# A change to a kernel

A Trainium2 kernel in raw Bass. Each change is traced through the code before it is run; then its result is given, and at the end why.

## The inputs

From the reference program:

~~~python
D_MODEL = 1024
BATCH = 1
SEQ = 512
DEPTH = 2
PLE_DIM = 256
HEAD_DIM = 64
ROPE_THETA = 10000.0
Q_BLOCK = 128
NEG = -1e30
BIG = 1e30
EPS = 1e-6
H_A = 8
W_A = H_A * HEAD_DIM
FORGET_BIAS_MEAN = 4.0
H_B = 8
G_B = 2
W_B = H_B * HEAD_DIM
KV_B = G_B * HEAD_DIM
L_CMP = 32
CMP_STRIDE = 16
CMP_HIDDEN = 256
L_SEL = 64
TOP_N = 16
SEL_Q_BLOCK = 64
WINDOW = 512
H_C = 4
DH_C = HEAD_DIM
W_C = H_C * 2 * DH_C
N_BRANCH = 3
SPLIT_SIZES = (W_A, W_A, W_A, H_A, W_A,
               W_B, KV_B, KV_B, KV_B, KV_B, KV_B, KV_B, 3 * H_B, W_B,
               2 * H_C * DH_C, 2 * H_C * DH_C, W_C, W_C,
               N_BRANCH * D_MODEL)
N_IN = sum(SPLIT_SIZES)
kernel_name = 'hybrid_fox_nsa_diff_gated_merge'
_drawn_inputs = setup_inputs
def setup_inputs(seed: int = 0) -> dict:
    key = jax.random.key(seed)
    ks = jax.random.split(key, 24)
    f32 = jnp.float32
    def nrm(k, shape, scale):
        return jax.random.normal(k, shape, f32) * scale
    x = nrm(ks[0], (BATCH, SEQ, D_MODEL), 1.0)
    p = nrm(ks[1], (DEPTH, BATCH, SEQ, PLE_DIM), 1.0)
    offset = jax.random.randint(ks[2], (BATCH, 1), 0, 1024, dtype=jnp.int32)
    positions = offset + jnp.arange(SEQ, dtype=jnp.int32)[None, :]
    return {
        'x': x,
        'p': p,
        'positions': positions,
        'norm_g': 1.0 + nrm(ks[3], (DEPTH, D_MODEL), 0.02),
        'w_in': nrm(ks[4], (DEPTH, D_MODEL, N_IN), D_MODEL ** -0.5),
        'b_forget': FORGET_BIAS_MEAN + nrm(ks[5], (DEPTH, H_A), 0.5),
        'cmp_pe_k': nrm(ks[6], (DEPTH, L_CMP, HEAD_DIM), 0.1),
        'cmp_w1_k': nrm(ks[7], (DEPTH, L_CMP * HEAD_DIM, CMP_HIDDEN), (L_CMP * HEAD_DIM) ** -0.5),
        'cmp_b1_k': nrm(ks[8], (DEPTH, CMP_HIDDEN), 0.01),
        'cmp_w2_k': nrm(ks[9], (DEPTH, CMP_HIDDEN, HEAD_DIM), CMP_HIDDEN ** -0.5),
        'cmp_pe_v': nrm(ks[10], (DEPTH, L_CMP, HEAD_DIM), 0.1),
        'cmp_w1_v': nrm(ks[11], (DEPTH, L_CMP * HEAD_DIM, CMP_HIDDEN), (L_CMP * HEAD_DIM) ** -0.5),
        'cmp_b1_v': nrm(ks[12], (DEPTH, CMP_HIDDEN), 0.01),
        'cmp_w2_v': nrm(ks[13], (DEPTH, CMP_HIDDEN, HEAD_DIM), CMP_HIDDEN ** -0.5),
        'diff_lam': nrm(ks[14], (DEPTH, 4, DH_C), 0.1),
        'diff_subln_g': 1.0 + nrm(ks[15], (DEPTH, 2 * DH_C), 0.02),
        'w_br_a': nrm(ks[16], (DEPTH, W_A, D_MODEL), W_A ** -0.5),
        'w_br_b': nrm(ks[17], (DEPTH, W_B, D_MODEL), W_B ** -0.5),
        'w_br_c': nrm(ks[18], (DEPTH, W_C, D_MODEL), W_C ** -0.5),
        'w_out': nrm(ks[19], (DEPTH, D_MODEL, D_MODEL), D_MODEL ** -0.5),
        'w_ple': nrm(ks[20], (DEPTH, PLE_DIM, D_MODEL), PLE_DIM ** -0.5),
        'w_ple_gate': nrm(ks[21], (DEPTH, D_MODEL, D_MODEL), D_MODEL ** -0.5),
        'final_g': 1.0 + nrm(ks[22], (D_MODEL,), 0.02),
    }
def setup_inputs(seed=0):
    import zlib
    import numpy as np
    out = dict(_drawn_inputs(seed))
    spreads = {}
    factors = {'norm_g': 4.647,
     'b_forget': 2.827,
     'cmp_pe_k': 8.0,
     'cmp_w1_k': 3.285,
     'cmp_b1_k': 8.0,
     'cmp_w2_k': 3.374,
     'cmp_pe_v': 4.86,
     'cmp_b1_v': 23.221,
     'diff_subln_g': 8.0,
     'final_g': 7.97}
    for name, (base, spread) in spreads.items():
        noise = np.random.default_rng([zlib.crc32(name.encode()), seed]).standard_normal(out[name].shape)
        drawn = base * np.exp(spread * noise) if base else spread * noise
        out[name] = __import__('jax').numpy.asarray(drawn.astype(out[name].dtype))
    for name, factor in factors.items():
        out[name] = (out[name] * factor).astype(out[name].dtype)
    return out
~~~

## The kernel

This version passes the check below. Parts that the changes do not touch are left out, as marked.

~~~python
from contextlib import ExitStack
import numpy as np
import concourse.bass as bass
from concourse import mybir
ALU = mybir.AluOpType
ACT = mybir.ActivationFunctionType
AX = mybir.AxisListType
F32 = mybir.dt.float32
F32R = mybir.dt.float32r
BF16 = mybir.dt.bfloat16
I32 = mybir.dt.int32
P = 128
HD = 64
# ... lines 14 to 23 left out
RAW = 4
SPL = 2
NP_ = 4
# ... lines 27 to 32 left out
    return "ABC"[u // 4]
def dense_tiles():
    st = {-1: [("va", 0), ("va", 1), ("va", 2), ("va", 3), ("fg", 0), ("qa", 0), ("ka", 0), ("qa", 1)]}
# ... lines 36 to 42 stand in the diff
    st[7] = [("qc", 0), ("zb", 3), ("kc", 0), ("mga", 6), ("bra", 6), ("mga", 7), ("bra", 7)]
    st[8] = [("qc", 1), ("mgb", 0), ("kc", 1), ("zc", 0), ("brb", 0), ("mgb", 1), ("brb", 1)]
    st[9] = [("qc", 2), ("mgb", 2), ("kc", 2), ("zc", 1), ("brb", 2), ("mgb", 3), ("brb", 3)]
    st[10] = [("qc", 3), ("mgb", 4), ("kc", 3), ("zc", 2), ("brb", 4), ("mgb", 5), ("brb", 5)]
    st[11] = [("mgb", 6), ("brb", 6), ("mgb", 7), ("brb", 7), ("zc", 3), ("mgc", 0), ("mgc", 1)]
    return st
KT = {"bra": 4, "brb": 4, "brc": 4, "ple": 2}
ROTATED = ("qb", "ksb", "kwb", "qc", "kc")
# ... lines 51 to 56 left out
    return 4 if kind in ("w1k", "w1v") else kt(kind)
def evac_first(tiles, t):
    return tiles[t][0] in ROTATED + VALUES and t + 1 < len(tiles) and kt(tiles[t + 1][0]) == 8 \
        and tiles[t + 1][0] not in ("w1k", "w1v")
class Count:
    def __init__(self):
        self.order = {}
    def add(self, key):
        assert key not in self.order, key
        self.order[key] = len(self.order) + 1
    def after(self, key):
        return self.order[key]
    def __len__(self):
        return len(self.order)
def make_schedule(NQ):
    stages = dense_tiles()
    tiles = []
# ... lines 74 to 92 left out
    follow = []
# ... lines 94 to 102 left out
    def emit_group(g):
        t, k = g
        items.append(("mm", t, k))
        kind = tiles[t][0]
        step_follow()
# ... lines 108 to 115 stand in the diff
                follow.extend([[3, ("lf1", t)], [7, ("gates", t)], [9, ("lf2", t)]])
            if kind == "brb" and tiles[t][1] == 7:
                for u in range(8, 11):
                    follow.append([1 + u - 8, ("YS", u)])
            if kind in ("kcb", "vcb"):
                follow.extend([[1, ("half", t)], [2, ("flat", t)], [5, ("flatlo", t)]])
            if kind == "w1k" and tiles[t][1] == 3:
                follow.extend([[12, ("ht", t)], [16, ("kcmp", t)]])
            if kind == "w1v" and tiles[t][1] == 3:
# ... lines 125 to 131 left out
    for s in range(UNITS):
        groups = list(dense_groups(s))
        rs = [r for r, x in enumerate(rows) if x[0] == s]
# ... lines 135 to 137 left out
        for t, _ in groups:
# ... lines 139 to 209 left out
def hybrid_trunk(nc, x, p, positions, norm_g, w_in, b_forget, cmp_pe_k, cmp_w1_k, cmp_b1_k, cmp_w2_k,
                 cmp_pe_v, cmp_w1_v, cmp_b1_v, cmp_w2_v, diff_lam, diff_subln_g,
                 w_br_a, w_br_b, w_br_c, w_out, w_ple, w_ple_gate, final_g, rope_consts, layer_consts, out):
    _, S, D = x.shape
# ... lines 214 to 220 left out
    tiles, rows, prob_rows, items = make_schedule(NQ)
# ... lines 222 to 224 left out
    T3 = T2 + 2 * NM
    assert NM % 4 == 0
# ... lines 227 to 233 stand in the diff
            kind, n, _ = tiles[it[1]]
            if kind in ACT_EVAC:
                act_evac.add(it[1])
            if kind in DVE_EVAC:
                dve_evac.add(it[1])
            if kind in ROTATED:
# ... lines 240 to 247 stand in the diff
            (pt_act if it[1] % 2 and branch(prob_rows[it[1]][0]) == "B" else pt_dve).add(it[1])
        elif it[0] == "YS":
            ysplit.add(it[1])
    DA0 = NM
    rows_before = {}
    for r, x_ in enumerate(rows):
        rows_before.setdefault(x_[0], r)
    th_slot, n_th = {}, 0
    for t, (kind, n, _) in enumerate(tiles):
        if kind in ("fg", "za", "zb", "zc", "mga", "mgb", "mgc"):
# ... lines 258 to 263 left out
    for k, x_ in enumerate(prob_rows):
# ... lines 265 to 273 left out
    def sources(L, kind, n):
# ... lines 275 to 278 left out
        if kind in ("qb", "zb"):
            return [(slice(0, P), slice(HD * g, HD * g + HD), w_cols(L, w_in, COL[kind] + 256 * g + HD * n, HD, 8))
                    for g in range(2)]
        if kind in ("w1k", "w1v"):
            w = cmp_w1_k if kind == "w1k" else cmp_w1_v
            src = w[bass.ds(L, 1), n * 512:(n + 1) * 512, :]
            return [(slice(0, P), slice(0, HIDDEN), src.rearrange("a (k p) n -> p (a k) n", p=P))]
        if kind in ("mga", "mgb", "mgc"):
# ... lines 287 to 291 left out
        if kind in ("bra", "brc"):
# ... lines 293 to 301 left out
    for t, (kind, n, _) in enumerate(tiles):
# ... lines 303 to 305 left out
    with ctx:
        def sb(name, shape, dt=F32):
            return ctx.enter_context(nc.sbuf_tensor(name, shape, dt))
# ... lines 309 to 311 left out
        def sem(name):
            s = ctx.enter_context(nc.semaphore(name))
            sems.append(s)
            return s
        xT = sb("xT", [P, NM, S])
        acc = sb("acc", [P, NM, S])
        h_hi = sb("h_hi", [P, NM, S], F32R)
        h_lo = sb("h_lo", [P, NM, S], F32R)
# ... lines 320 to 333 stand in the diff
        x1_lo = part(NM, NM).rearrange("p (m s) -> p m s", m=NM)
        y_hi = sb("y_hi", [P, 4, S], F32R)
        y_lo = sb("y_lo", [P, 4, S], F32R)
        y_f = sb("y_f", [P, 4, S])
        v_ac = sb("v_ac", [P, NQ, 512])
        v_b = sb("v_b", [P, NQ, 256])
        probs = sb("probs", [P, NP_, S])
        pT = sb("pT", [P, 2, S])
        zs = sb("zs", [P, S])
# ... lines 343 to 352 stand in the diff
        ssum = zs
        ident = sb("ident", [P, P])
        ones = sb("ones", [P, 1])
        maskb = sb("maskb", [P, S], BF16)
# ... lines 357 to 363 stand in the diff
        w2v = y_f[:, 1, 384:512].rearrange("p (a c) -> p a c", a=2)
        bfor = sb("bfor", [8, 1])
        lconst = sb("lconst", [P, 2])
        rconst = sb("rconst", [P, 2])
        lams = sb("lams", [P, 8])
        gsc = sb("gsc", [P, 1])
# ... lines 370 to 375 stand in the diff
        pcT = sb("pcT", [P, 2, P])
        cmx = sb("cmx", [P, 2 * NQ])
        nmax = sb("nmax", [P, 8])
        sums = sb("sums", [P, 2, NQ, 6])
# ... lines 380 to 386 stand in the diff
        msq = sb("msq", [P, 4, NQ])
        halfs = sb("halfs", [P, NQ])
        sqj = cs_[:].rearrange("p i h c -> p (i h c)")[:, 0:P]
        lamr = tmp[:, 0:4 * HD]
        hacc = tmp[0:2 * C32, 0:HIDDEN]
        b1 = {"w1k": qf[0:2 * C32, 0:HIDDEN], "w1v": pcT[0:2 * C32].rearrange("p g q -> p (g q)")}
# ... lines 393 to 396 left out
        Sc = [bank("S0"), bank("S1")]
# ... lines 398 to 401 left out
        def f(ap):
            return ap.bitcast(F32)
        i_ld, i_const, i_pe, i_dve, i_act = (sem(n) for n in ("i_ld", "i_const", "i_pe", "i_dve", "i_act"))
# ... lines 405 to 411 left out
        tile_of = {x_[:2]: t for t, x_ in enumerate(tiles)}
        names = ("par2_ld h_hi_s h_lo_s act_hi dve_lo pe_dense act_evac dve_evac dve_chain sw_ld pool_rot dve_rm "
# ... lines 414 to 421 stand in the diff
        o_xg, o_tr, o_ev, o_nrm, o_sum, o_ms, o_pow, o_new, o_sd, o_sa = (sem(n) for n in (
            "o_xg", "o_tr", "o_ev", "o_nrm", "o_sum", "o_ms", "o_pow", "o_new", "o_sd", "o_sa"))
# ... lines 424 to 430 left out
        def pt_wait(M, eng, k):
# ... lines 432 to 453 left out
            return ("gate", "ple")[(t - T2) % 2]
        def landed_at(t):
# ... lines 456 to 468 stand in the diff
                rows_ = [(norm_g.rearrange("a (m p) -> (a m) p", p=P), 0, PAR_PK),
                         (cmp_pe_k.rearrange("a (m two) d -> (a m) (two d)", two=2), PAR_PK, 16 * DEPTH),
# ... lines 471 to 473 left out
                def x_part(j):
                    cols = slice(j * D // XQ, (j + 1) * D // XQ)
                    sp.dma_start(x_tok[:, :, cols], x.rearrange("a (t p) d -> p (a t) d", p=P)[:, :, cols]).then_inc(i_x[j], 16)
                x_part(0)
                for src, r, n in rows_:
                    sp.dma_start(prow[r:r + n, :], src).then_inc(i_par, 16)
                for L in range(DEPTH):
                    M, raw_ld = MM[L], raw_lds[L]
                    def load(L, kind, n, t):
                        for ps, cs, src in sources(L, kind, n):
                            width = HIDDEN if kind in ("w1k", "w1v") else P
                            dst = raw[ps, ring(L, t, RAW), 0:kt(kind) * P].rearrange("p (k n) -> p k n", n=width)[:, :, cs]
# ... lines 486 to 522 left out
                    for dst, src in small:
                        sp.dma_start(dst, src).then_inc(M["par2_ld"], 16)
                    for t in range(RAW, 6):
                        static_load(t)
                    for it in items:
                        if it[0] == "end" and tiles[it[1]][0] in ROTATED:
                            n = rots.after(it[1])
# ... lines 530 to 540 stand in the diff
                        static_load(t)
                for i in range(NQ):
                    sp.wait_ge(o_sa if i % 2 else o_sd, i // 2 + 1)
                    sp.dma_start(out.rearrange("a (t p) d -> p (a t) d", p=P)[:, i, :], x_tok[:, i, :]).then_inc(o_st[i % 2], 16)
                for j in range(2):
                    sp.wait_ge(o_st[j], 32)
            @block.gpsimd
            def _(pool):
                pool.memset(ident[:], 0.0).then_inc(i_const, 1)
                pool.wait_ge(i_const, 1)
                pool.affine_select(out=ident[:], in_=ident[:], compare_op=ALU.not_equal, fill=1.0, base=0,
                                   pattern=[[-1, P]], channel_multiplier=1).then_inc(i_const, 1)
                pool.memset(ones[:], 1.0).then_inc(i_const, 1)
                pool.memset(maskb[:], 0.0).then_inc(i_const, 1)
                pool.memset(cmask[:], 0.0).then_inc(i_const, 1)
# ... lines 556 to 563 stand in the diff
                                   pattern=[[P, NQ], [-CS, C32]], channel_multiplier=1).then_inc(i_const, 1)
# ... lines 565 to 571 stand in the diff
                    pool.memset(flat, 0.0).then_inc(M["zero_s"], 1)
                    pool.wait_ge(M["nm_s"], L + 1)
                    pool.tensor_tensor(nrm[:, 2, :], nrm[:, 1, :], halfs[:], ALU.pow).then_inc(M["npow_s"], 1)
                    for it in items:
                        if it[0] == "swap":
                            n = rots.after(it[1])
# ... lines 578 to 589 stand in the diff
                    pool.wait_ge(M["dve_merge"], 1)
                    pool.memset(ssum[:], 0.0).then_inc(M["pool_sum"], 1)
                    for m in range(NM - last):
# ... lines 593 to 598 left out
            def _(pe):
                pe.wait_ge(i_const, 3)
# ... lines 601 to 614 left out
                for L in range(DEPTH):
# ... lines 616 to 619 left out
                    def dense(kind, t, k, step=None):
# ... lines 621 to 624 left out
                        last = k == kt(kind) - 1
# ... lines 626 to 632 left out
                    def hidden(n, t, k):
                        cs = slice(k * HIDDEN, (k + 1) * HIDDEN)
                        o = Dn[ring(L, t, 2)][:, 0:HIDDEN]
                        sl, m, last = ring(L, t, SPL), 4 * n + k, k == 3
# ... lines 637 to 660 left out
                    for it in items:
                        what = it[0]
                        if what == "mm":
                            t, k = it[1:]
                            kind, n, _ = tiles[t]
# ... lines 666 to 731 left out
                            pe.wait_ge(M["act_evac"], act_evac.after(tile_of[("qb", u - 4)]))
# ... lines 733 to 743 left out
                        elif what == "S":
                            r = it[1]
                            u, i, m, _ = rows[r]
                            b = u % 2
                            if i == 0:
                                if m == "a":
                                    pe.wait_ge(M["dve_evac"], dve_evac.after(tile_of[("ka", u)]))
# ... lines 751 to 777 stand in the diff
                            if m == "c":
                                pe.wait_ge(M["dve_comb"], NQ * (u - 8) + i + 1)
# ... lines 780 to 783 left out
                            src = probs[:, (r - 1 if m == "c" else r) % NP_, :]
# ... lines 785 to 787 left out
                        elif what == "V":
                            k = it[1]
                            u, i, m, h, r, last = prob_rows[k]
# ... lines 791 to 802 left out
                            else:
                                bi = 1 if m == "sel" else 2
                                c0 = (bi - 1) * P + HD * h
# ... lines 806 to 909 left out
            def _(act):
                A = act.activation
                act.wait_ge(i_const, 3)
                A(nrm[:, 3, 0:1], ones[:], ACT.Square).then_inc(i_act, 1)
                for L in range(DEPTH):
                    M, raw_ld, last_layer = MM[L], raw_lds[L], L == DEPTH - 1
                    def hi(t, i=None, k=8, parts=(0, 1)):
# ... lines 917 to 926 left out
                        for h in parts:
                            half = slice(h * n // 2, (h + 1) * n // 2)
# ... lines 929 to 953 left out
                    for it in items:
                        what = it[0]
                        if what == "mm" and it[1] == HEAD - 1:
                            k = it[2]
                            act.wait_ge(M["xn_s"], NM * L + k + 1)
                            if k < NM - 1:
                                act.wait_ge(M["va_step"], (NM - 1) * L + k + 1)
                            else:
                                act.wait_ge(M["pe_dense"], HEAD)
# ... lines 963 to 969 stand in the diff
                            kind, n, s = tiles[t]
                            D = Dn[ring(L, t, 2)]
# ... lines 972 to 974 left out
                            if kind in ACT_EVAC:
                                act.wait_ge(M["pe_dense"], t + 1)
                            if kind in ("fg", "za", "zb", "zc", "mga", "mgb", "mgc"):
                                c = len(th_free)
                                if c == 0:
                                    act.wait_ge(M["h2_lo_s"], NM * (L + 1))
# ... lines 981 to 987 left out
                                    th_free.append((M["dve_evac"], dve_evac.after(tile_of[("br" + kind[2], n)])))
                                else:
                                    th_free.append((M["dve_evac"], DE0 + n + 1))
                                A(th[:, c % 2, :], D[:], ACT.Tanh, scale=0.5).then_inc(M["act_evac"], 1)
                            if kind in ("qa", "ka"):
                                if n >= 2:
                                    act.wait_ge(M["pe_s"], rows_before[n - 1])
                                dst = (q_hi if kind == "qa" else k_hi)[n % 2]
                                A(dst, D[:], ACT.Copy, scale=QSCALE if kind == "qa" else 1.0).then_inc(M["act_evac"], 1)
# ... lines 997 to 1004 stand in the diff
                                A(dst[:], D[:], ACT.Copy, scale=QSCALE if kind[0] == "q" else 1.0).then_inc(M["act_evac"], 1)
                            if kind in VALUES:
                                if last_vt is not None:
                                    act.wait_ge(M["pe_misc"], misc.after(("vt", last_vt)))
                                last_vt = t
                                A(vT, D[:], ACT.Copy).then_inc(M["act_evac"], 1)
                            if kind in ("w1k", "w1v") and n == 3:
                                act.wait_ge(M["dve_evac"], dve_evac.after(t))
                                A(hth, hacc, ACT.Tanh, scale=0.5).then_inc(M["act_hid"], 1)
                            if late_hi:
                                hi(t + 2)
                        elif what == "flat":
                            t = it[1]
                            act.wait_ge(M["dve_evac"], dve_evac.after(t))
                            if tiles[t][0] == "vcb":
                                act.wait_ge(M["pe_dense"], tile_of[("w1k", 3)] + 1)
                            A(flat_hi, flat, ACT.Copy).then_inc(M["act_flat"], 1)
                        elif what == "lf1":
                            act.wait_ge(M["lf_s"], L + 1)
                            A(lf[:, 2, :], lf[:, 1, :], ACT.Exp, scale=-1.0).then_inc(M["act_lf"], 1)
                            act.wait_ge(M["lam_s"], L + 1)
                            A(lams[:, 2:4], lams[:, 0:2], ACT.Exp).then_inc(M["act_lam"], 1)
                            act.wait_ge(M["act_lf"], 1)
                            A(lf[:, 3, :], lf[:, 2, :], ACT.Ln, bias=1.0).then_inc(M["act_lf"], 1)
# ... lines 1029 to 1039 stand in the diff
                                n = (i + 1) * P
                                c = {"a": 0, "c": 0, "sel": 2, "win": 4}[m] + h
                                act.wait_ge(M["dve_max"], r + 1)
                                A(probs[:, r % NP_, 0:n], probs[:, r % NP_, 0:n], ACT.Exp, scale=-1.0,
                                  bias=nmax[:, r % 8:r % 8 + 1], accum_out=sums[:, u % 2, i, c:c + 1]).then_inc(M["act_exp"], 1)
                        elif what == "T" and it[1] in pt_act.order:
                            copy_pt(M, act, it[1])
                        elif what == "cs":
                            act.wait_ge(M["cs_s"], it[1] - 3)
                            if it[1] > 4:
                                act.wait_ge(M["pe_misc"], misc.after(("ct", it[1] - 1)))
# ... lines 1051 to 1062 left out
                                act.wait_ge(M["pe_dense"], tile_of[(("bra", "brb")[u // 4 - 1], NM - 1)] + 1)
# ... lines 1064 to 1106 left out
                    def next_hi(t, parts):
# ... lines 1108 to 1110 left out
                        for h in parts:
                            half = slice(h * n // 2, (h + 1) * n // 2)
                            A(w_hi[:, ring(L + 1, t, SPL), half], raw[:, ring(L + 1, t, RAW), half], ACT.Copy).then_inc(MM[L + 1]["act_hi"], 1)
                    for m in range(NM):
# ... lines 1115 to 1122 left out
                        if not last_layer:
                            A(h_hi[:, m, :], xT[:, m, :], ACT.Copy, scale=gain(L + 1, m)).then_inc(MM[L + 1]["h_hi_s"], 1)
                        act.wait_ge(M["pool_sum"], max(m, 1))
                        A(probs[:, m % 2, :], xT[:, m, :], ACT.Square).then_inc(M["act_sq"], 1)
                        if last_layer:
                            if m >= 2:
                                act.wait_ge(o_tr, m - 1)
                            A(probs[:, 2 + m % 2, :], xT[:, m, :], ACT.Copy, scale=par[:, PAR_FIN + m:PAR_FIN + m + 1]).then_inc(o_xg, 1)
                act.wait_ge(o_new, 4)
                act.wait_ge(o_ev, NM)
                for i in range(1, NQ, 2):
# ... lines 1134 to 1140 stand in the diff
                    def link(ins):
                        nonlocal chained
                        chained += 1
                        ins.then_inc(M["dve_chain"], 1)
                        dve.wait_ge(M["dve_chain"], chained)
                    TT, STT, TS, RED = dve.tensor_tensor, dve.scalar_tensor_tensor, dve.tensor_scalar, dve.tensor_reduce
                    def lo(t, i=None, k=8):
                        sl, n = ring(L, t, SPL), (kt(kind_of(t)) if i is None else k) * P
                        for h, half in enumerate((slice(0, n // 2), slice(n // 2, n))):
                            dve.wait_ge(M["act_hi"], 2 * t + 1 + h if i is None else i * 8 + (2 * t + 1 + h))
                            TT(w_lo[:, sl, half], raw[:, ring(L, t, RAW), half], f(w_hi[:, sl, half]), ALU.subtract).then_inc(M["dve_lo"], 1)
# ... lines 1152 to 1191 left out
                    if L == 0:
# ... lines 1193 to 1196 left out
                        def angle_step(n):
# ... lines 1198 to 1205 left out
                            elif n == 2:
                                ins = TS(rs[:], rx[:], 1.0 / (2 * np.pi), MAGIC, ALU.mult, ALU.add)
                            elif n == 3:
                                ins = TS(rs[:], rs[:], MAGIC, None, ALU.subtract)
                            elif n < 7:
                                ins = STT(rx[:], rs[:], -(c1, c2, c3)[n - 4], rx[:], ALU.mult, ALU.add)
# ... lines 1212 to 1222 stand in the diff
                            ins.then_inc(i_ang, 1)
                    def blocks(t, g):
                        p0 = (PAR_PK if tiles[t][0] == "kcb" else PAR_PV) + 16 * L
                        tok = Dn[ring(L, t, 2)][HD * g:HD * g + HD, :].rearrange("p (c s) -> p s c", s=CS)
                        for par_ in range(2):
                            ps = slice(HD * par_, HD * par_ + HD)
# ... lines 1229 to 1234 left out
                    for it in items:
# ... lines 1236 to 1239 left out
                            dve.wait_ge(M["act_flat"], 1 if tiles[it[1]][0] == "kcb" else 2)
# ... lines 1241 to 1257 left out
                        elif what == "end":
# ... lines 1259 to 1269 left out
                            if kind == "fg":
                                dve.wait_ge(M["par2_ld"], 128)
                                TS(lf[:, 0, :], Db[0:8, :], bfor[:, 0:1], None, ALU.add).then_inc(done, 1)
                                dve.wait_ge(done, dve_evac.after(t))
                                link(TS(lf[:, 1, :], lf[:, 0, :], -1.0, None, ALU.mult))
                                TT(lf[:, 1, :], lf[:, 1, :], lf[:, 0, :], ALU.max).then_inc(M["lf_s"], 1)
                                lv = lamr.rearrange("p (a two d) -> p a two d", a=2, two=2)
                                link(TT(tmp[:, 2 * P:3 * P].rearrange("p (a d) -> p a d", a=2), lv[:, :, 0, :], lv[:, :, 1, :], ALU.mult))
                                RED(lams[:, 0:2], tmp[:, 2 * P:3 * P].rearrange("p (a d) -> p a d", a=2), AX.X, ALU.add).then_inc(M["lam_s"], 1)
                            elif kind in ("qa", "ka"):
                                src, dst = (q_hi, q_lo) if kind == "qa" else (k_hi, k_lo)
                                STT(dst[n % 2], Db[:], QSCALE if kind == "qa" else 1.0, f(src[n % 2]),
                                    ALU.mult, ALU.subtract).then_inc(done, 1)
# ... lines 1283 to 1294 stand in the diff
                                else:
                                    dve.wait_ge(M["zero_s"], L + 1)
                                blocks(t, 0)
                            elif kind in ("w1k", "w1v"):
                                if n == 0 and kind == "w1v":
                                    dve.wait_ge(M["pe_misc"], misc.after(("ht", tile_of[("w1k", 3)])))
                                if n:
                                    dve.wait_ge(done, dve_evac.after(tile_of[(kind, n - 1)]))
# ... lines 1303 to 1307 left out
                            elif kind in ("bra", "brb"):
                                first = kind == "bra"
                                dst = acc[:, n, :] if first else rt[:]
                                dve.wait_ge(M["act_evac"], act_evac.after(tile_of[("mg" + kind[2], n)]))
# ... lines 1312 to 1337 left out
                        elif what == "vt":
                            t = it[1]
                            kind, n, s = tiles[t]
                            dst = v_b[:, :, P * (kind == "vwb"):P * (kind == "vwb") + P] if kind[0:2] in ("vs", "vw") else v_ac[:, :, n * P:(n + 1) * P]
# ... lines 1342 to 1349 left out
                        elif what == "ht":
                            dve.wait_ge(M["pe_misc"], misc.after(it))
# ... lines 1352 to 1354 left out
                        elif what == "kcmp":
                            dve.wait_ge(M["pe_misc"], misc.after(it))
                            for g in range(2):
                                ps = slice(HD * g, HD * g + HD)
                                ins = TS(kcmpT[ps, C32 * g:C32 * g + C32], Mb[ps, C32 * g:C32 * g + C32], 0.5, None, ALU.mult)
# ... lines 1360 to 1379 stand in the diff
                                dve.wait_ge(M["pe_s"], r + 1)
                                if r >= 8:
# ... lines 1382 to 1384 left out
                                dve.tensor_tensor_reduce(probs[:, r % NP_, 0:n], Sc[r % 2][:, 0:n], maskb[:, S - n:S],
                                                         -1.0, 3.0e38, ALU.add, ALU.min,
                                                         nmax[:, r % 8:r % 8 + 1]).then_inc(M["dve_max"], 1)
                        elif what == "T" and it[1] in pt_dve.order:
                            copy_pt(M, dve, it[1])
                        elif what == "CB":
                            r = it[1]
                            u, i, _, _ = rows[r]
# ... lines 1393 to 1574 left out
def kernel(**inputs):
# ... lines 1576 to 1581 left out
    half = HD // 2
# ... lines 1583 to 1587 left out
    for name in _INS + ["rope_consts", "layer_consts"]:
# ... lines 1589 to 1591 left out
        args.append(nc.dram_tensor(f"in_{name}_dram", a.shape, _mybir.dt.from_np(a.dtype), kind="ExternalInput").ap())
    args.append(nc.dram_tensor("out_dram", inputs["x"].shape, F32, kind="ExternalOutput").ap())
# ... lines 1594 to 1596 left out
~~~

## The check

Each version is built for the chip and then run in the instruction-level simulator with its race detector on. The run must end, and the outputs must be finite and agree with the reference within bounds. A version can fail by a data race, a semaphore race, a deadlock, NaN or inf, wrong values, a read of memory that it has not written, or a refusal by the build. The simulator fills memory that was never written with NaN and refuses most reads of bytes that still belong to an earlier tile.

## Change 1, to the kernel above

~~~diff
--- before.py
+++ after.py
@@ -36,7 +36,7 @@
     st[0] = [("kcb", 0), ("ka", 1), ("za", 0), ("w1k", 0)]
     st[1] = [("qa", 2), ("ka", 2), ("w1k", 1), ("ksb", 0), ("w1k", 2), ("za", 1)]
     st[2] = [("qa", 3), ("w1k", 3), ("ka", 3), ("za", 2), ("vcb", 0)]
-    st[3] = [("qb", 0), ("w1v", 0), ("kwb", 0), ("w1v", 1), ("za", 3), ("w1v", 2), ("vsb", 0), ("w1v", 3), ("vwb", 0)]
+    st[3] = [("qb", 0), ("w1v", 0), ("vsb", 0), ("w1v", 1), ("kwb", 0), ("w1v", 2), ("za", 3), ("w1v", 3), ("vwb", 0)]
     st[4] = [("qb", 1), ("vc", 0), ("zb", 0), ("mga", 0), ("bra", 0), ("mga", 1), ("bra", 1)]
     st[5] = [("qb", 2), ("vc", 1), ("zb", 1), ("mga", 2), ("bra", 2), ("mga", 3), ("bra", 3)]
     st[6] = [("qb", 3), ("vc", 2), ("zb", 2), ("vc", 3), ("mga", 4), ("bra", 4), ("mga", 5), ("bra", 5)]
@@ -108,8 +108,10 @@
         if k == steps(kind) - 1:
             items.append(("end", t))
             if kind in ROTATED:
-                follow.append([8, ("swap", t)])
-                follow.append([11, ("rot", t)])
+                at = 11 if tiles[t][2] < 4 else 9
+                follow.append([at - 3, ("swap", t)])
+                follow.append([at, ("rot", t)])
+                follow.append([17 if kind == "kwb" else at + 1, ("put", t)])
             if kind in VALUES:
                 follow.append([5, ("vt", t)])
             if kind == "fg":
@@ -227,7 +229,7 @@
     assert all(kind == "va" for kind, _, _ in tiles[:HEAD])
     PAR_PK, PAR_PV, PAR_SUB, PAR_FIN = NM * DEPTH, (NM + 16) * DEPTH, (NM + 32) * DEPTH, (NM + 33) * DEPTH
     PAR = PAR_FIN + NM
-    act_evac, dve_evac, rots, qk_ready, misc = Count(), Count(), Count(), Count(), Count()
+    act_evac, dve_evac, rots, placed, misc = Count(), Count(), Count(), Count(), Count()
     pt_act, pt_dve, ysplit, hids = Count(), Count(), Count(), Count()
     for it in items:
         if it[0] == "end":
@@ -240,8 +242,8 @@
                 rots.add(it[1])
             if kind in ("w1k", "w1v") and n == 3:
                 hids.add(kind)
-        elif it[0] == "rot":
-            qk_ready.add(tiles[it[1]][:2])
+        elif it[0] == "put":
+            placed.add(tiles[it[1]][:2])
         elif it[0] in ("vt", "gates", "ht", "kcmp", "vcmp", "cs", "ct", "Y"):
             misc.add(it)
         elif it[0] == "T":
@@ -320,14 +322,15 @@
         raw = sb("raw", [P, RAW, 8 * P])
         w_hi = sb("w_hi", [P, SPL, 8 * P], F32R)
         w_lo = sb("w_lo", [P, SPL, 8 * P], F32R)
-        at_arena = -(-nc.sbuf_base // 32) * 32
         arena = sb("arena", [P, 16 * S], F32R)
-        vbd = nc.alloc_sbuf_tensor_at("vbd", [P, 2, P], F32, offset=at_arena + 12 * S * 4)
         def part(n, k=1):
             return arena[:, n * S:(n + k) * S]
-        q_hi, q_lo = [part(0), part(1)], [part(2), part(3)]
-        k_hi, k_lo = [part(4), part(5)], [part(6), part(7)]
-        ks_hi, ks_lo, kw_hi, kw_lo = part(8), part(9), part(10), part(11)
+        def half(h):
+            return slice(HD * h, HD * h + HD)
+        q_hi, q_lo = [part(0), part(2)], [part(1), part(3)]
+        k_hi, k_lo = [part(4), part(6)], [part(5), part(7)]
+        q_st = [[part(2 * b + h) for h in range(2)] for b in range(2)]
+        KC, KS, KW = (4, 8), 8, 12
         flat_both = part(12, 4).rearrange("p (m c) -> p m c", m=16)
         flat_hi, flat_lo = flat_both[:, :, 0:2 * C32], flat_both[:, :, 2 * C32:4 * C32]
         x1_hi = part(0, NM).rearrange("p (m s) -> p m s", m=NM)
@@ -343,10 +346,12 @@
         th = sb("th", [P, 2, S])
         vT = y_f[:, 3, :]
         qf = sb("qf", [P, S])
+        at_ck = -(-nc.sbuf_base // 32) * 32
+        ck = sb("ck", [P, S], F32R)
+        rc = sb("rc", [P, S])
         rx = sb("rx", [P, S])
+        trio = nc.alloc_sbuf_tensor_at("trio", [P, 3 * S], F32, offset=at_ck)
         rs = sb("rs", [P, S])
-        rb = sb("rb", [P, S])
-        rc = sb("rc", [P, S])
         flat = v_b[:].rearrange("p i c -> p (i c)").rearrange("p (m c) -> p m c", m=16)
         cosT = sb("cosT", [P, S])
         sinT = sb("sinT", [P, S])
@@ -357,7 +362,6 @@
         cmask = sb("cmask", [P, NQ, C32])
         self_ = sb("self_", [P, 8])
         selr = sb("selr", [P, 8], F32R)
-        ck = sb("ck", [P, S], F32R)
         par = sb("par", [P, PAR])
         nrm = sb("nrm", [P, 5, NQ])
         w2k = y_f[:, 1, 128:384].rearrange("p (a c) -> p a c", a=2)
@@ -370,6 +374,7 @@
         gates = sb("gates", [P, NQ, 24])
         lf = probs[0:8]
         hid = y_f[:, 2, :].rearrange("p (a g b c) -> p a g b c", a=2, g=2, b=4)
+        vbd = sb("vbd", [P, 2, P])
         kcmpT = sb("kcmpT", [P, 2 * C32])
         cs_ = sb("cs_", [P, NQ, 2, C32])
         pc = cs_
@@ -380,7 +385,7 @@
         coef = sb("coef", [P, 2, 8])
         y_q = sb("y_q", [P, NQ, P])
         prow = y_q[0:PAR, 0, :]
-        diag = rb
+        diag = rs
         xn = [probs[:, j, :] for j in range(NP_)] + [th[:, 0, :], th[:, 1, :], y_f[:, 0, :], y_f[:, 2, :]]
         rcol = nrm[:, 4, :]
         tmp = sb("tmp", [P, 384])
@@ -414,8 +419,8 @@
                  "dve_rs act_rot qk_s pe_s dve_max act_exp dve_comb pe_t pt_act_s pt_dve_s pe_v dve_norm_o yq_s yqc_s "
                  "pe_misc dve_misc dve_ysplit act_ys dve_hid act_hid act_lf ck_s cs_s act_cx cprob_s ms_s pool_pow "
                  "act_msq act_merge dve_merge act_x1 x1_s dve_acc dve_x act_sq pool_sum pe_p dve_p act_p flat_s "
-                 "act_flat").split()
-        once = "nm_s npow_s diag_s pe_norm pe_rb lam_s act_lam lf_s p_ld zero_s xn_s vz_s va_step h2_hi_s h2_lo_s".split()
+                 "act_flat put_s").split()
+        once = "nm_s npow_s diag_s pe_norm pe_rb lam_s act_lam lf_s p_ld zero_s xn_s va_step h2_hi_s h2_lo_s".split()
         ONCE = {n: sem(n) for n in once}
         MM = [{**ONCE, **{n: sem(f"{n}_{L}") for n in names}} for L in range(DEPTH)]
         raw_lds = [[sem(f"raw_ld{j}_{L}") for j in range(RAW)] for L in range(DEPTH)]
@@ -456,13 +461,30 @@
             if t < T0:
                 return landed[t]
             return slot_sum[t % RAW] + 16 * ((t - T0) // RAW + 1)
-        def rot_dst(kind, n):
-            if kind == "ksb":
-                return ks_hi, ks_lo, None
+        def early(kind, n):
+            return kind in ("ksb", "kwb") or (kind, n) == ("qb", 0)
+        def rot_hi(kind, n):
+            return rx[:].bitcast(F32R) if early(kind, n) else ck[:]
+        def places(kind, n):
+            c0 = S if early(kind, n) else 0
+            if kind[0] == "q":
+                return [(q_st[n % 2][h][half(g), :], trio[half(h), c0 + g * S:c0 + (g + 1) * S]) for h in range(2) for g in range(2)]
+            at = {"ksb": KS, "kwb": KW, "kc": KC[n % 2]}[kind]
+            return [(part(at + 2 * h, 2)[half(g), :], trio[half(h), c0:c0 + 2 * S]) for h in range(2) for g in range(2)]
+        def place(M, eng, t):
+            kind, n, _ = tiles[t]
+            eng.wait_ge(M["qk_s"], rots.after(t))
             if kind == "kwb":
-                return kw_hi, kw_lo, None
-            u = (4 if kind == "qb" else 8) + n
-            return (k_hi[u % 2], k_lo[u % 2], u) if kind == "kc" else (q_hi[u % 2], q_lo[u % 2], u)
+                eng.wait_ge(M["pe_dense"], tile_of[("w1v", 3)] + 1)
+            elif kind != "ksb":
+                eng.wait_ge(M["pe_s"], rows_before[(4 if kind == "qb" else 8) + n - 1])
+            for dst, src in places(kind, n):
+                eng.dma_start(f(dst), src).then_inc(M["put_s"], 16)
+        put_sum, at_ = {}, 0
+        for x_ in placed.order:
+            at_ += 16 * len(places(*x_))
+            put_sum[x_] = at_
+        put_before = {x_: put_sum[x_] - 16 * len(places(*x_)) for x_ in put_sum}
         with nc.Block() as block:
             @block.sync
             def _(sp):
@@ -530,11 +552,13 @@
                             src = qf if tiles[it[1]][0] == "qb" else rx
                             sp.wait_ge(M["act_evac"], act_evac.after(it[1]))
                             if n > 1:
-                                sp.wait_ge(M["pool_rot"], n - 1)
+                                sp.wait_ge(M["dve_rs"], n - 1)
                             for a, b in ((0, 32), (32, 0), (64, 96), (96, 64)):
                                 sp.dma_start(rs[a:a + 32, :], src[b:b + 32, :]).then_inc(M["sw_ld"], 16)
                         if it[0] == "end" and it[1] + 6 < T0 + 4:
                             static_load(it[1] + 6)
+                        if it[0] == "put":
+                            place(M, sp, it[1])
                     sp.wait_ge(M["dve_ysplit"], 12)
                     sp.dma_start(p_tok, p[bass.ds(L, 1)].rearrange("a b (t p) c -> p (a b t) c", p=P)).then_inc(M["p_ld"], 16)
                     for t in range(T0 + RAW, T3):
@@ -556,8 +580,9 @@
                 pool.memset(self_[:], 0.0).then_inc(i_const, 1)
                 pool.memset(halfs[:], -0.5).then_inc(i_const, 1)
                 pool.memset(kcmpT[:], 0.0).then_inc(i_const, 1)
+                pool.memset(vbd[:], 0.0).then_inc(i_const, 1)
                 pool.memset(f(ck[:]), 0.0).then_inc(i_const, 1)
-                pool.wait_ge(i_const, 9)
+                pool.wait_ge(i_const, 10)
                 pool.affine_select(out=maskb[:, S - P:S], in_=maskb[:, S - P:S], compare_op=ALU.is_ge, fill=NEG, base=0,
                                    pattern=[[-1, P]], channel_multiplier=1).then_inc(i_const, 1)
                 pool.affine_select(out=cmask[:], in_=cmask[:], compare_op=ALU.is_ge, fill=NEG, base=-31,
@@ -565,7 +590,7 @@
                 for n, r in enumerate((0, 32, HD, HD + 32)):
                     pool.affine_select(out=self_[:], in_=self_[:], compare_op=ALU.not_equal, fill=1.0, base=-r,
                                        pattern=[[-1, 8]], channel_multiplier=1).then_inc(i_const, 1)
-                    pool.wait_ge(i_const, 12 + n)
+                    pool.wait_ge(i_const, 13 + n)
                 pool.tensor_copy(selr[:], self_[:]).then_inc(i_const, 1)
                 for L in range(DEPTH):
                     M, last = MM[L], L == DEPTH - 1
@@ -578,12 +603,7 @@
                             if L == 0 and n == 1:
                                 pool.wait_ge(i_ang, ANGLE_STEPS + 1)
                             pool.wait_ge(M["sw_ld"], 64 * n)
-                            if n > 1:
-                                pool.wait_ge(M["dve_rs"], n - 1)
-                            pool.tensor_tensor(rb[:], rs[:], sinT[:], ALU.mult).then_inc(M["pool_rot"], 1)
-                        if it[0] == "ht" and tiles[it[1]][0] == "w1v":
-                            pool.wait_ge(M["pe_dense"], it[1] + 1)
-                            pool.memset(vbd[:], 0.0).then_inc(M["vz_s"], 1)
+                            pool.tensor_tensor(rs[:], rs[:], sinT[:], ALU.mult).then_inc(M["pool_rot"], 1)
                         if it[0] == "YN":
                             pool.wait_ge(M["ms_s"], it[1] - 7)
                             pool.tensor_tensor(msq[:, 2, :], msq[:, 1, :], halfs[:], ALU.pow).then_inc(M["pool_pow"], 1)
@@ -751,27 +771,30 @@
                                     if u == 0:
                                         pe.wait_ge(M["ck_s"], 3)
                                 elif m == "c":
-                                    pe.wait_ge(M["qk_s"], qk_ready.after(("kc", u - 8)))
-                                elif m == "sel":
-                                    pe.wait_ge(M["qk_s"], qk_ready.after(("qb", u - 4)))
-                            if r >= 2:
-                                pe.wait_ge(M["dve_max"], r)
-                            ka, kb = {"a": (k_hi[b], k_lo[b]), "c": (k_hi[b], k_lo[b]),
-                                      "sel": (ks_hi, ks_lo), "win": (kw_hi, kw_lo)}[m]
+                                    pe.wait_ge(M["put_s"], max(put_sum[("qc", u - 8)], put_sum[("kc", u - 8)]))
+                                elif u > 4:
+                                    pe.wait_ge(M["put_s"], put_sum[("qb", u - 4)])
+                                else:
+                                    pe.wait_ge(M["put_s"], max(put_sum[("qb", 0)], put_sum[("ksb" if m == "sel" else "kwb", 0)]))
                             n = (i + 1) * P
                             qs = slice(i * P, n)
-                            for step, (qx, kx) in enumerate(((q_hi[b], ka), (q_lo[b], ka), (q_hi[b], kb))):
-                                last = step == 2 and m != "a"
+                            if m == "a":
+                                if r >= 2:
+                                    pe.wait_ge(M["dve_max"], r)
+                                for step, (qx, kx) in enumerate(((q_hi, k_hi), (q_lo, k_hi), (q_hi, k_lo))):
+                                    for h in range(2):
+                                        pe.matmul(Sc[h][:, 0:n], qx[b][half(h), qs], kx[b][half(h), 0:n], start=(step == 0), stop=False)
                                 for h in range(2):
-                                    ps = slice(HD * h, HD * h + HD)
-                                    ins = pe.matmul(Sc[h][:, 0:n], qx[ps, qs], kx[ps, 0:n], start=(step == 0), stop=last)
-                                    if last:
-                                        ins.then_inc(M["pe_s"], 1)
-                            if m == "a":
-                                for h in range(2):
-                                    ps, hh = slice(HD * h, HD * h + HD), 2 * u + h
+                                    ps, hh = half(h), 2 * u + h
                                     pe.matmul(Sc[h][:, 0:n], selr[ps, hh:hh + 1].to_broadcast([HD, P]), ck[ps, 0:n],
                                               start=False, stop=True).then_inc(M["pe_s"], 1)
+                            else:
+                                at = {"c": KC[u % 2], "sel": KS, "win": KW}[m]
+                                for h in range(2):
+                                    pe.wait_ge(M["dve_max"], r - 1 + h)
+                                    qx = q_st[b][h][:, qs]
+                                    pe.matmul(Sc[h][:, 0:n], qx, part(at + 2 * h)[:, 0:n], start=True, stop=False)
+                                    pe.matmul(Sc[h][:, 0:n], qx, part(at + 2 * h + 1)[:, 0:n], start=False, stop=True).then_inc(M["pe_s"], 1)
                         elif what == "T":
                             k = it[1]
                             u, i, m, h, r, _ = prob_rows[k]
@@ -963,7 +986,7 @@
                             A(h_hi[:, k, :], xn[k], ACT.Copy).then_inc(M["h2_hi_s"], 1)
                         elif what == "mm" and it[1:] == (HEAD + 2, 0) and L == 0:
                             act.wait_ge(i_ang, ANGLE_STEPS)
-                            A(cosT[:], rb[:], ACT.Sin).then_inc(i_act, 1)
+                            A(cosT[:], rs[:], ACT.Sin).then_inc(i_act, 1)
                             A(rc[:], rx[:], ACT.Sin).then_inc(i_act, 1)
                         elif what == "end":
                             t = it[1]
@@ -997,8 +1020,9 @@
                             if kind in ROTATED:
                                 r = rots.after(t)
                                 if r > 1:
-                                    act.wait_ge(M["sw_ld"], 64 * (r - 1))
                                     act.wait_ge(M["dve_rm"], r - 1)
+                                    if kind == "kwb":
+                                        act.wait_ge(M["put_s"], put_before[(kind, n)])
                                 if kind == "qb" and n:
                                     act.wait_ge(M["pe_misc"], misc.after(("cs", 3 + n)))
                                 dst = qf if kind == "qb" else rx
@@ -1029,11 +1053,10 @@
                         elif what == "rot":
                             t = it[1]
                             kind, n, s = tiles[t]
-                            hi_, lo_, u = rot_dst(kind, n)
                             act.wait_ge(M["dve_rs"], rots.after(t))
-                            if u is not None and u >= 2:
-                                act.wait_ge(M["pe_s"], rows_before[u - 1])
-                            A(hi_, rc[:], ACT.Copy).then_inc(M["act_rot"], 1)
+                            if (kind, n) == ("qb", 1):
+                                act.wait_ge(M["pe_s"], rows_before[4])
+                            A(rot_hi(kind, n), rc[:], ACT.Copy).then_inc(M["act_rot"], 1)
                         elif what == "S":
                             for r in (it[1], it[1] + 1):
                                 u, i, m, h = rows[r]
@@ -1134,7 +1157,7 @@
                     A(x_tok[:, i, :], x_tok[:, i, :], ACT.Copy, scale=rcol[:, i:i + 1]).then_inc(o_sa, 1)
             @block.vector
             def _(dve):
-                dve.wait_ge(i_const, 16)
+                dve.wait_ge(i_const, 17)
                 for L in range(DEPTH):
                     M, last_layer = MM[L], L == DEPTH - 1
                     chained = 0
@@ -1212,11 +1235,11 @@
                             elif n == 7:
                                 ins = TS(rx[:], rx[:], -3.1415925, 3.1415925, ALU.max, ALU.min)
                             elif n == 8:
-                                ins = TS(rb[:], rx[:], -1.0, None, ALU.mult)
+                                ins = TS(rs[:], rx[:], -1.0, None, ALU.mult)
                             elif n == 9:
-                                ins = TT(rb[:], rb[:], rx[:], ALU.max)
+                                ins = TT(rs[:], rs[:], rx[:], ALU.max)
                             elif n == 10:
-                                ins = TS(rb[:], rb[:], -1.0, float(np.pi / 2), ALU.mult, ALU.add)
+                                ins = TS(rs[:], rs[:], -1.0, float(np.pi / 2), ALU.mult, ALU.add)
                             else:
                                 dve.wait_ge(i_act, 3)
                                 ins = TS(sinT[:], rc[:], rconst[:, 1:2], None, ALU.mult)
@@ -1283,12 +1306,6 @@
                             elif kind in ("za", "zb", "zc"):
                                 slot = th_slot[t]
                                 STT(zs[:], th[:, slot, :], 1.0, Db[:], ALU.add, ALU.mult).then_inc(done, 1)
-                            elif kind in ROTATED:
-                                r = rots.after(t)
-                                dve.wait_ge(M["act_evac"], act_evac.after(t))
-                                if r > 1:
-                                    dve.wait_ge(M["qk_s"], r - 1)
-                                TT(rc[:], (qf if kind == "qb" else rx)[:], cosT[:], ALU.mult).then_inc(M["dve_rm"], 1)
                             elif kind in ("kcb", "vcb"):
                                 if kind == "vcb":
                                     dve.wait_ge(M["flat_s"], 1)
@@ -1360,20 +1377,23 @@
                             ins.then_inc(M["dve_misc"], 1)
                         elif what == "vcmp":
                             dve.wait_ge(M["pe_misc"], misc.after(it))
-                            dve.wait_ge(M["vz_s"], L + 1)
                             for q in range(4):
                                 ps, cs = slice(32 * q, 32 * q + 32), slice(HD * (q % 2), HD * (q % 2) + HD)
                                 ins = TS(vbd[ps, q // 2, cs], Mb[ps, cs], 0.5, None, ALU.mult)
                             ins.then_inc(M["dve_misc"], 1)
                         elif what == "rot":
                             t = it[1]
-                            hi_, lo_, u = rot_dst(*tiles[t][:2])
                             r = rots.after(t)
+                            kind, n, _ = tiles[t]
+                            dve.wait_ge(M["act_evac"], act_evac.after(t))
+                            if r > 1:
+                                dve.wait_ge(M["put_s"], put_before[(kind, n)])
+                            TT(rc[:], (qf if kind == "qb" else rx)[:], cosT[:], ALU.mult).then_inc(M["dve_rm"], 1)
                             dve.wait_ge(M["pool_rot"], r)
                             dve.wait_ge(M["dve_rm"], r)
-                            TT(rc[:], rc[:], rb[:], ALU.add).then_inc(M["dve_rs"], 1)
+                            TT(rc[:], rc[:], rs[:], ALU.add).then_inc(M["dve_rs"], 1)
                             dve.wait_ge(M["act_rot"], r)
-                            TT(lo_, rc[:], f(hi_), ALU.subtract).then_inc(M["qk_s"], 1)
+                            TT(rc[:].bitcast(F32R), rc[:], f(rot_hi(kind, n)), ALU.subtract).then_inc(M["qk_s"], 1)
                         elif what == "S":
                             for r in (it[1], it[1] + 1):
                                 n = (rows[r][1] + 1) * P
~~~

### Trace

1. Hunks in order.
- `st[3]`: new order qb0, w1v0, vsb0, w1v1, kwb0, w1v2, za3, w1v3, vwb0.
- `emit_group`: swap and rot delays depend on the stage; a new `put` item follows (17 for kwb).
- Counters: `qk_ready` becomes `placed`, counted on `put`.
- Arena: `vbd` alias dropped; q/k parts renumbered; `q_st`, `KC=(4,8)`, `KS=8`, `KW=12`.
- `ck`, `rc`, `rx` made adjacent under the F32 alias `trio`; `rb` dropped.
- `vbd` becomes its own tensor; `diag = rs`.
- Semaphores: `put_s` added per layer, `vz_s` removed.
- `places`/`place`: four SP DMAs per rotated tile, `trio` to arena.
- SP swap waits on `dve_rs`; SP issues `place`.
- Pool: one more memset, `i_const` thresholds +1, `rs` multiplied in place, per-layer `vbd` memset removed.
- PE `S`: waits on `put_s`; stacked 128-row matmuls for c, sel, win.
- ACT: `cosT` from `rs`, `sw_ld` wait dropped, kwb waits `put_s`, hi copied to `rot_hi`.
- DVE: threshold 17, angle steps in `rs`, `rc` multiply moved to `rot`, lo written into `rc`.

2. Constants. Increments before `pool.wait_ge(i_const, 10)`: ident 2, ones, maskb, cmask, self_, halfs, kcmpT, vbd, ck = 10. Two selects give 12, four more give 13 to 16, `selr` gives 17. All three thresholds match.

3. Space. `rb` frees 2048 B per partition and `vbd` adds 2·128·4 = 1024 B, so the total shrinks.

4. Layout. `trio` columns 0:512 are `ck`, 512:1024 `rc`, 1024:1536 `rx`; each is 2048 B, so they are contiguous from `at_ck`. Late tiles (`c0=0`): g=0 is `ck` (hi), g=1 is `rc` (lo). Early tiles (`c0=S`): g=0 is `rc` (lo), g=1 is `rx` (hi). For q, `q_st[b][h]` receives both terms of head h on its two halves. For k, `part(at+2h,2)` receives both terms on each half. The two matmuls sum (q_hi+q_lo)·k_0 + (q_hi+q_lo)·k_1, which is symmetric in the order of hi and lo. Heads sit on `half(h)` as the old `ps` did. The arithmetic holds.

5. DMA legality. Is `f(dst)` into an F32R tensor a cast? The Trainium skill ("DMA: Bandwidth & Descriptors") states that a float32r destination always casts and that casting is SWDGE only. Here the destination operand is bitcast to F32 and the source is F32, so it is a plain copy on SP. Both sides take partitions from dim 0, 64 each, with contiguous rows of 2048 or 4096 B. Whether the build accepts F32R matmul operands that a DMA wrote as F32, the Trainium skill does not say; the source values are rounded by the F32R-typed ACT and DVE writes. This stays open as a risk of refusal.

6. `put_s`, one semaphore for all puts. Rotation order: ksb (1), qb0 (2), kwb (3), qb1..3 (4 to 6), qc0, kc0, and on. Each put adds 64: 64, 128, 192, ... up to 14·64 = 896. Can two puts be in flight together? Put r waits `qk_s >= r`. The DVE instruction that raises it follows `dve.wait_ge(M["put_s"], put_before[(kind, n)])`, the full sum of all earlier puts. So put r starts only after put r-1 has landed, and every wait is a multiple of 64. The same skill page warns that DMAs in flight on one semaphore can fill each other's count; waiting on the whole group of four avoids that.

7. `rs` in place. SP swap n waits `dve_rs >= n-1`, the last read of `rs` by rotation n-1, which itself follows `pool_rot >= n-1`. Pool waits `sw_ld >= 64n`; DVE reads after `pool_rot >= r`. First swap of layer 0 against ACT's `cosT` read of `rs`: the swap waits `act_evac` of ksb, an ACT instruction issued stages after the Sin at `(HEAD+2, 0)`; that increment is attached to a later instruction of a strict FIFO queue. The uses of `diag`, now `rs`, are left out.

8. `rx` as source, hi and put source. Early hi write: ACT waits `dve_rs >= r`, which follows `dve_rm` (DVE read of `rx`) and `pool_rot`, hence `sw_ld` (DMA read of `rx`). Closed. Evacuation of kwb into `rx`: `put_s >= put_before = 128` covers the puts of ksb and qb0, and through `qk_s` the DVE reads of their hi. Dropped `sw_ld` wait: `dve_rm >= r-1` comes after `put_before[r-1]`, so swap r-2 is complete, but not swap r-1.

9. Following that gap. For qc0 (r=7) then kc0 (r=8), both evacuate into `rx`. SP swap 7 reads `rx` after `act_evac` and `dve_rs >= 6`, then increments `sw_ld`. ACT's evacuation of kc0 waits `dve_rm >= 7` and `pe_dense`. `dve_rm` 7 is the `TT(rc, rx, cosT)` that precedes `dve.wait_ge(M["pool_rot"], r)`, so it says nothing about swap 7. Does ACT's own queue close it? In `st[7]`, zb3 (8 groups) and kc0 (8 groups) follow qc0, so end(kc0) comes 16 groups later, while `rot` for qc0 comes after 9. ACT's `rot` item for r=7 holds `act.wait_ge(M["dve_rs"], rots.after(t))`, which follows `pool_rot >= 7` and `sw_ld >= 448`. It is earlier on ACT's queue, so the write is ordered. kc0 to qc1: four tiles between. In `st[8]`, qc1, mgb0, kc1 again gives 16 > 9. kc1 to qc2 is longer still. qb tiles sit a stage apart. The gap in step 8 is shut by item order.

10. kwb evacuation and item order. qb0 ends, then w1v0 (4), vsb0 (8), w1v1 (4), kwb0 (8) give 24 groups; qb0's rot (11) and put (12) precede it. Had the old order stayed it would be 12, which explains the reorder. kwb's put into parts 12 to 15 (`flat_both`) waits `pe_dense >= w1v3+1`; w1v2, za3, w1v3 take 4+8+4 = 16 groups, and the put comes at 17. SP's loads for those tiles were issued six tiles earlier, so no cycle forms there.

11. `ck`. First late write is qb1, after `pe_s >= rows_before[4]`, when all branch A reads are done. Later writes follow `dve_rs`, hence `put_before`. After layer 0, `ck` holds rotated values on all partitions; layer 1 multiplies unselected rows by zeros of `selr`, finite times zero. The writer of `ck` and its ordering against the last put are left out; PE waits on that put before unit 11.

12. Arena reuse. kc0 goes to parts 4 to 7 after `rows_before[7]`; branch A is finished. kc1 goes to parts 8 to 11 (KS) after `rows_before[8]`, all branch B rows done. kc2 waits `rows_before[9]` (unit 8 done), kc3 `rows_before[10]` (unit 9 done). qb0 goes to parts 0,1, held by unit 2, after `rows_before[3]`. ksb has no wait on parts 8 to 11; in layer 1 `x1_lo` matmuls precede ksb's own matmuls on PE.

13. PE waits. `dve_max >= r-1+h` frees `Sc[h]`, last read by row r-2+h. Each bank has one group with `start=True` first. `vbd` off-diagonal blocks stay zero, since DVE writes only the diagonal ones; its wait at `i_const >= 17` covers the memset.

14. Weighing. No certain fault was found. The riskiest new access is ACT's overwrite of `rx` without the `sw_ld` wait, closed by `act.wait_ge(M["dve_rs"], rots.after(t))` in the earlier `rot` item. Possible faults rank: a refusal over F32R writers, a race in unprinted `diag` or `ck` lines, a deadlock from SP blocking in `place`. The forecast is a pass.

Verdict before the run: it passes the check (chance of passing: 62 in 100).

### Result

The version read memory that it had not written, or went out of bounds.

~~~text
RuntimeError: Attempt to read data for sbuf tensor trio_49 (id: 27) accessed memory that's potentially conflicting with
  - rc (line 310, 
~~~

## Why change 1 failed

Another version passed the same check. Against the failing version (the hunks that bear on the fault; 3 others are left out):

~~~diff
--- before.py
+++ after.py
@@ -346,12 +345,9 @@
         th = sb("th", [P, 2, S])
         vT = y_f[:, 3, :]
         qf = sb("qf", [P, S])
-        at_ck = -(-nc.sbuf_base // 32) * 32
-        ck = sb("ck", [P, S], F32R)
-        rc = sb("rc", [P, S])
         rx = sb("rx", [P, S])
-        trio = nc.alloc_sbuf_tensor_at("trio", [P, 3 * S], F32, offset=at_ck)
-        rs = sb("rs", [P, S])
+        rcs = sb("rcs", [P, 2 * S])
+        rc, rs = rcs[:, 0:S], rcs[:, S:2 * S]
         flat = v_b[:].rearrange("p i c -> p (i c)").rearrange("p (m c) -> p m c", m=16)
         cosT = sb("cosT", [P, S])
         sinT = sb("sinT", [P, S])
@@ -386,6 +383,7 @@
         y_q = sb("y_q", [P, NQ, P])
         prow = y_q[0:PAR, 0, :]
         diag = rs
+        new_hi, new_lo = rs[:].bitcast(F32R), rc[:].bitcast(F32R)
         xn = [probs[:, j, :] for j in range(NP_)] + [th[:, 0, :], th[:, 1, :], y_f[:, 0, :], y_f[:, 2, :]]
         rcol = nrm[:, 4, :]
         tmp = sb("tmp", [P, 384])
@@ -461,16 +459,12 @@
             if t < T0:
                 return landed[t]
             return slot_sum[t % RAW] + 16 * ((t - T0) // RAW + 1)
-        def early(kind, n):
-            return kind in ("ksb", "kwb") or (kind, n) == ("qb", 0)
-        def rot_hi(kind, n):
-            return rx[:].bitcast(F32R) if early(kind, n) else ck[:]
         def places(kind, n):
-            c0 = S if early(kind, n) else 0
             if kind[0] == "q":
-                return [(q_st[n % 2][h][half(g), :], trio[half(h), c0 + g * S:c0 + (g + 1) * S]) for h in range(2) for g in range(2)]
+                return [(q_st[n % 2][h][half((h + part_) % 2), :], rcs[half(h), part_ * S:(part_ + 1) * S])
+                        for h in range(2) for part_ in range(2)]
             at = {"ksb": KS, "kwb": KW, "kc": KC[n % 2]}[kind]
-            return [(part(at + 2 * h, 2)[half(g), :], trio[half(h), c0:c0 + 2 * S]) for h in range(2) for g in range(2)]
+            return [(part(at + 2 * h, 2)[half(g), :], rcs[half(h), :]) for h in range(2) for g in range(2)]
         def place(M, eng, t):
             kind, n, _ = tiles[t]
             eng.wait_ge(M["qk_s"], rots.after(t))
@@ -552,7 +546,7 @@
                             src = qf if tiles[it[1]][0] == "qb" else rx
                             sp.wait_ge(M["act_evac"], act_evac.after(it[1]))
                             if n > 1:
-                                sp.wait_ge(M["dve_rs"], n - 1)
+                                sp.wait_ge(M["put_s"], put_before[tiles[it[1]][:2]])
                             for a, b in ((0, 32), (32, 0), (64, 96), (96, 64)):
                                 sp.dma_start(rs[a:a + 32, :], src[b:b + 32, :]).then_inc(M["sw_ld"], 16)
                         if it[0] == "end" and it[1] + 6 < T0 + 4:
@@ -1054,9 +1046,7 @@
                             t = it[1]
                             kind, n, s = tiles[t]
                             act.wait_ge(M["dve_rs"], rots.after(t))
-                            if (kind, n) == ("qb", 1):
-                                act.wait_ge(M["pe_s"], rows_before[4])
-                            A(rot_hi(kind, n), rc[:], ACT.Copy).then_inc(M["act_rot"], 1)
+                            A(new_hi, rc[:], ACT.Copy).then_inc(M["act_rot"], 1)
                         elif what == "S":
                             for r in (it[1], it[1] + 1):
                                 u, i, m, h = rows[r]
@@ -1384,16 +1374,12 @@
                         elif what == "rot":
                             t = it[1]
                             r = rots.after(t)
-                            kind, n, _ = tiles[t]
-                            dve.wait_ge(M["act_evac"], act_evac.after(t))
-                            if r > 1:
-                                dve.wait_ge(M["put_s"], put_before[(kind, n)])
-                            TT(rc[:], (qf if kind == "qb" else rx)[:], cosT[:], ALU.mult).then_inc(M["dve_rm"], 1)
                             dve.wait_ge(M["pool_rot"], r)
+                            TT(rc[:], (qf if tiles[t][0] == "qb" else rx)[:], cosT[:], ALU.mult).then_inc(M["dve_rm"], 1)
                             dve.wait_ge(M["dve_rm"], r)
                             TT(rc[:], rc[:], rs[:], ALU.add).then_inc(M["dve_rs"], 1)
                             dve.wait_ge(M["act_rot"], r)
-                            TT(rc[:].bitcast(F32R), rc[:], f(rot_hi(kind, n)), ALU.subtract).then_inc(M["qk_s"], 1)
+                            TT(new_lo, rc[:], rs[:], ALU.subtract).then_inc(M["qk_s"], 1)
                         elif what == "S":
                             for r in (it[1], it[1] + 1):
                                 n = (rows[r][1] + 1) * P
~~~

`trio = nc.alloc_sbuf_tensor_at("trio", [P, 3 * S], F32, offset=at_ck)` is a second tensor laid over `ck`, `rc` and `rx`. Its only uses are as DMA sources in `places`; no instruction writes under that name. The rule comes from the message and the stated check: most reads through one tensor of bytes that belong to another are refused.

The first `put` is ksb's, with `c0 = S`. It reads `trio[half(h), c0:c0 + 2 * S]`, columns 512:1536. DVE last wrote 512:1024 as `rc` and ACT wrote 1024:1536 as `rx`. This is likely the refused read; the message names `trio_49` and `rc`, not the instruction. The original kernel also had an alias, `vbd`, protected by `pool.memset(vbd[:], 0.0)` and DVE writes under its own name.

The repair allocates `rcs`, makes `rc` and `rs` views of it, writes `new_hi` and `new_lo` there and has `places` read `rcs`. Writer and reader now share one tensor, so the alias is gone, not hidden. Since `rs` becomes a put source, the swap waits on `put_before`.

By the code, likely only the checker objects: `place` waits on `qk_s`, which follows `act_rot`, so both writes precede the DMA, provided the three tensors lie back to back (not run).

The trace in hindsight. Step 4 went wrong: "`trio` columns 0:512 are `ck`, 512:1024 `rc`, 1024:1536 `rx`; each is 2048 B, so they are contiguous from `at_ck`." It treated equal addresses as enough and went on to the arithmetic. No step asked who writes those bytes under the name `trio`. Searching the diff for the name gives one allocation and two reads in `places`, no write, and the check's description states that most reads of bytes belonging to an earlier tile are refused. The same diff removes the `vbd` alias, which was written under its own name. Step 14 therefore named the wrong riskiest access.

The counts in steps 2, 3, 6, 9 and 10 recount correctly (10, 12, 16, 17; 14 × 64 = 896; 16, 24, 16 groups). The refusal feared in step 5 did not come: the build accepted `f(dst)`, and the passing version keeps it. The gap of step 8 is closed there by ACT's wait on `dve_rm`, as `dve_rm` now follows `pool_rot` and so `sw_ld`.

To carry over. When a change adds a tensor with `alloc_sbuf_tensor_at` over existing tensors, list its writers by name before its first read; if the bytes are written only under the other names, the simulator refuses most reads of them under the new name, however well semaphores order them. Slices of one allocation avoid this.
